# A change to a kernel

A Trainium2 kernel in raw Bass. Each change is traced through the code before it is run; then its result is given, and at the end why.

## The inputs

From the reference program:

~~~python
D_MODEL = 1024
BATCH = 1
SEQ = 128
DEPTH = 2
DEC_BATCH = 1
DEC_SEQ = 512
PAST_LEN = 128
GRID_W = 64
N_EVEN = (DEPTH + 1) // 2
N_ODD = DEPTH // 2
HA = 4
DKA = 128
DVA = 128
CHUNK_A = 64
HB = 4
DKB = 128
DVB = 128
CONV_K = 3
CHUNK_B = 64
HC = 16
KVH = 4
HD = 64
WINDOW = 128
QBLOCK = 128
ROPE_THETA = 10000.0
N_GROUPS = 4
EXPERTS_PER_GROUP = 4
N_EXPERTS = N_GROUPS * EXPERTS_PER_GROUP
TOP_K_IN_GROUP = 2
EXPERT_FF = 256
DN_ALPHA = (2 * DEPTH) ** 0.25
DN_BETA = (8 * DEPTH) ** -0.25
LN_EPS = 1e-5
EVEN_SPLIT_WIDTHS = (HA * DKA, HA * DKA, HA * DVA, HA * DVA, 4 * HA,
                     2 * HB * DKB + HB * DVB, HB * DVB, 2 * HB, 2 * HB)
EVEN_IN = sum(EVEN_SPLIT_WIDTHS)
EVEN_OUT = HA * DVA + HB * DVB
kernel_name = 'bidir_mlstm_deltanet_window_gqa_hmoe_step'
~~~

The reference program's inputs, by name, type and shape:

~~~text
x_prompt: float32 [1, 128, 1024]
x_sample: float32 [1, 512, 1024]
c: float32 [1, 1024]
c_ctx: float32 [1024]
state_mlstm_c: float32 [1, 1, 2, 4, 128, 128]
state_mlstm_n: float32 [1, 1, 2, 4, 128]
state_mlstm_m: float32 [1, 1, 2, 4]
state_delta: float32 [1, 1, 2, 4, 128, 128]
cache_k: float32 [1, 1, 4, 128, 64]
cache_v: float32 [1, 1, 4, 128, 64]
w_mod: float32 [2, 1024, 6144]
b_mod: float32 [2, 6144]
ln_g: float32 [2, 2, 1024]
ln_b: float32 [2, 2, 1024]
w_in_even: float32 [1, 1024, 4128]
mlstm_gate_b: float32 [1, 2, 2, 4]
mlstm_norm_g: float32 [1, 512]
delta_conv_w: float32 [1, 3, 1536]
delta_a_log: float32 [1, 2, 4]
delta_dt_bias: float32 [1, 2, 4]
delta_norm_g: float32 [1, 512]
w_out_even: float32 [1, 1024, 1024]
w_qkv_odd: float32 [1, 1024, 1536]
attn_sink: float32 [1, 16]
w_out_odd: float32 [1, 1024, 1024]
w_grp: float32 [2, 1024, 4]
b_grp: float32 [2, 4]
w_erouter: float32 [2, 4, 1024, 4]
b_erouter: float32 [2, 4, 4]
w_gate: float32 [2, 16, 1024, 256]
w_up: float32 [2, 16, 1024, 256]
w_down: float32 [2, 16, 256, 1024]
~~~

## The kernel

This version passes the check below. Parts that the changes do not touch are left out, as marked.

~~~python
import concourse.bass as bass
from concourse import mybir
from contextlib import ExitStack
import numpy as np
D = 1024
P = 128
KT = D // P
TILES = 5
T = TILES * P
LAT = T - P
HEADS = 4
HW = HEADS * P
DEPTH = 2
EVEN_IN = 4128
NEXP, GRP, EPG, FF = 16, 4, 4, 256
# ... lines 16 to 26 left out
BANKS = 8
PIECES = 4
GROUPS = [(l, q) for l in range(DEPTH) for q in range(3)]
SMALLS = 2456
# ... lines 31 to 36 stand in the diff
    m[C_ID] = p == f
    m[C_FLIP] = p + f == P - 1
# ... lines 39 to 47 left out
def masks():
# ... lines 49 to 51 left out
def iotas():
# ... lines 53 to 77 left out
DURING = ((), ((0, 0), (1, 0)), ((0, 1),), ((1, 1),), ((0, 2),))
def fills(stage, step):
# ... lines 80 to 86 stand in the diff
    piece = plan.get(stage, {}).get(step)
    return [("mod",) + piece] if piece else []
def pieces(stage):
    return [item for step in range(10) for item in fills(stage, step) if item[0] == "mod"]
def unit_fills(stage, step):
    out = []
    for item in fills(stage, step):
        if item[0] == "modT":
            out.append(item)
        elif item[3] == 0:
            out.append(("open",) + item[1:3])
# ... lines 98 to 103 stand in the diff
    out = [(("mod", 0, 0, j), j) for j in range(PIECES - 1)] + [(("in", "gates"), 3), (("mod", 0, 0, PIECES - 1), 3)]
    for n, name in enumerate(("qa", "ka", "va", "oa", "vd", "kd", "qd", "zb")):
# ... lines 106 to 112 stand in the diff
def unit_order():
    u = [("cT",)]
    u += [("convT",)]
    def hT(l, tiles):
        return [("hT", l, t, g) for t in tiles for g in range(2)]
# ... lines 118 to 142 left out
    def router(l):
        out = []
        for t in range(TILES + 1):
            if t < TILES:
                out += [("h2T", l, t, g) for g in range(2)]
            if t:
# ... lines 149 to 156 stand in the diff
    for t in range(TILES):
        u += out_tile(1, t)
    u += router(1)
    return u
def bank_plan(events):
    bank_of, occupant, last, pinned = {}, {}, [None] * BANKS, []
    units, at = [], 0
# ... lines 164 to 169 stand in the diff
            pinned.append(at)
# ... lines 171 to 175 left out
        if e[0] != "mod":
            while at in pinned:
                at = (at + 1) % BANKS
# ... lines 179 to 188 left out
        if e[0] != "mod":
            at = (at + 1) % BANKS
    return units, bank_of, occupant
def build(nc, ins, outs):
# ... lines 193 to 197 left out
    with ctx:
# ... lines 199 to 202 left out
        X = sb("X", [P, TILES, D])
        HT = sb("HT", [P, KT, T])
        SLOTS = sb("SLOTS", [P, NSLOT, SLOT])
        CST = sb("CST", [P, N_CONST, P])
        MB = sb("MB", [P, 3, P], mybir.dt.bfloat16)
        Z = sb("Z", [P, 6 * 2560])
# ... lines 209 to 222 left out
        PS = ctx.enter_context(nc.psum_tensor("PS", [P, BANKS, 512], f32))
        at = [0]
# ... lines 225 to 229 left out
        ident, flip, ones = CST[:, C_ID, :], CST[:, C_FLIP, :], CST[:, C_ONES, :]
        SCR = SLOTS[:, 2, :]
        PRE = Z[:, 12800:15360].rearrange("p (m t) -> p m t", m=4)
        BCF = BC[:, :, :].rearrange("p a b -> p (a b)")
        CN = Z[:, 12800:14864].rearrange("p (s u v) -> p s u v", s=2, u=2 * HEADS)
        SD = BCF[:, 2048:4096].rearrange("p (s u v) -> p s u v", s=2, u=2 * HEADS)
        csil = small(KT * 32)
        MODT = [small(KT * 4).rearrange("p (k j) -> p k j", k=KT) for _ in range(DEPTH)]
# ... lines 238 to 244 stand in the diff
        graw = small(TILES * 32).rearrange("p (t c) -> p t c", t=TILES)
        raw_at = at[0]
# ... lines 247 to 293 left out
        mask_in = SCR[:, 4 * P:7 * P].rearrange("p (n c) -> p n c", n=3)
# ... lines 295 to 376 left out
        NG = routing(1).bitcast(i32)
# ... lines 378 to 381 left out
        IOTA = small(73)
        STACK = IOTA[:, 41:73]
# ... lines 384 to 420 left out
        const_loaded = sem("const_loaded")
        x_loaded = sem("x_loaded")
# ... lines 423 to 425 left out
        unit_done = sem("unit_done")
        unit_out = sem("unit_out")
# ... lines 428 to 461 left out
        gain_loaded = sem("gain_loaded")
# ... lines 463 to 482 left out
        rows_gathered = [[sem(f"rows_gathered{l}_{n}") for n in range(3)] for l in range(DEPTH)]
        xt_done = sem("xt_done")
# ... lines 485 to 515 left out
        for item, slot in weight_loads():
# ... lines 517 to 528 left out
        def last_in_slot(n):
            return max(m for m in range(n) if slot_of(m) == slot_of(n))
# ... lines 531 to 537 stand in the diff
                s = slot_of(load_no[item] + j)
                count[s] += 16 * dmas_of(item)
                arrived_at[load_no[item] + j] = count[s]
        for item in (("in", "gates"), ("mod", 0, 0, PIECES - 1)):
# ... lines 542 to 564 left out
        def slot_cols(n, k, cols):
            item = item_of[n]
            if item == ("mod", 0, 0, 2):
                s = SLOTS[:, 2, 1024:5120]
            elif item == ("in", "gates"):
                s = SLOTS[:, 2, 5120:5376]
            else:
                s = SLOTS[:, slot_of(n), :] if slot_of(n) < NSLOT else Z
            return s[:, 0:k * cols].rearrange("p (k c) -> p k c", k=k)
        w_in = ins["w_in_even"][0].rearrange("(k p) n -> p k n", p=P)
        in_at = {"qa": 0, "ka": 512, "va": 1024, "oa": 1536, "qd": 2064, "kd": 2576, "vd": 3088, "zb": 3600}
# ... lines 576 to 582 stand in the diff
                        sp.wait_ge(ml_done[d], 1)
                    sp.dma_start(outs[2][0, 0].rearrange("d h k v -> k (d h) v"), CN[:, 0, :, 0:P]).then_inc(states_stored, 16)
                    sp.dma_start(outs[3][0, 0].rearrange("d h k -> k (d h)"), CN[:, 0, :, P],
                                 allow_slow_non_contiguous=True).then_inc(states_stored, 16)
                if item == ("wout", 0, 1):
# ... lines 588 to 591 left out
                                 allow_slow_non_contiguous=True).then_inc(states_stored, 16)
                    for d in range(2):
# ... lines 594 to 600 stand in the diff
                        sp.wait_ge(mod_done, pieces_before(*before[1:]) + 1)
                    elif first_moe <= m < first_moe + ETILES:
                        sp.wait_ge(down_done, m - first_moe + 1)
                    else:
                        sp.wait_ge(unit_done, unit_no[last_unit(item_of[m])] + 1)
# ... lines 606 to 608 left out
                if kind == "mod":
                    _, l, q, j = item
# ... lines 611 to 614 left out
                    sp.dma_start(slot_cols(n, 2, 2048), w[:, 2 * j:2 * j + 2, cols]).then_inc(a, 16)
                elif item == ("in", "gates"):
                    dst = slot_cols(n, KT, 32)
                    sp.dma_start(dst[:, :, 0:16], w_in[:, :, 2048:2064]).then_inc(a, 16)
                    sp.dma_start(dst[:, :, 16:32], w_in[:, :, 4112:4128]).then_inc(a, 16)
                elif kind == "in":
                    c = in_at[item[1]]
# ... lines 622 to 628 stand in the diff
                    sp.dma_start(slot_cols(n, KT, 512), w[:, :, c * 512:(c + 1) * 512]).then_inc(a, 16)
                elif kind == "wout":
                    _, l, c = item
                    w = ins["w_out_odd"][0].rearrange("(b s i d) n -> s d b i n", b=2, s=2, i=4)
                    for side in range(2):
                        for b in range(2):
                            sp.dma_start(slot_cols(n, KT, 512)[HD * side:HD * side + HD, 4 * b:4 * b + 4],
# ... lines 636 to 649 left out
            def sync_moe(l):
# ... lines 651 to 654 left out
                if l == 0:
                    sp.wait_ge(unit_done, unit_no[("modT", 1)] + 1)
# ... lines 657 to 667 left out
                for u in range(3):
                    sp.wait_ge(unit_done, unit_no[last_unit(item_of[last_in_slot(n0 + u)])] + 1)
# ... lines 670 to 687 left out
                count_ = sp.value_load(NG[0:1, 0:1], min_val=NEXP, max_val=ETILES)
# ... lines 689 to 697 left out
                with sp.Fori(0, TAIL) as j:
# ... lines 699 to 716 stand in the diff
            for t in range(TILES):
                sp.wait_ge(ln_done, 2 * TILES + t + 1)
                dst = outs[0][0] if t == 0 else outs[1][0, (t - 1) * P:t * P, :]
                sp.dma_start(dst, X[:, t, :]).then_inc(x_stored, 16)
            sp.wait_ge(x_stored, 16 * TILES)
        @block.gpsimd
        def _(pool):
# ... lines 724 to 740 left out
            pool.memset(eps[:, 1:2], 1e-6).then_inc(pool_const, 1)
# ... lines 742 to 748 stand in the diff
            pool.dma_start(CN[:, 1, :, P], ins["state_mlstm_n"][0, 0].rearrange("d h k -> k (d h)"),
                           allow_slow_non_contiguous=True).then_inc(state_loaded, 16)
            pool.dma_start(LNT[:, 0, :], ins["ln_g"][0, 1].rearrange("(k p) -> p k", p=P),
# ... lines 752 to 757 stand in the diff
                for d in range(2):
# ... lines 759 to 765 left out
                    pool.tensor_tensor(heads(mlb(d, 2)), values_one(tile_at(d, s)), col(w, P + 1), ALU.mult)\
# ... lines 767 to 773 stand in the diff
            def first_mask(j, d):
# ... lines 775 to 832 left out
            def pool_moe(l):
# ... lines 834 to 851 left out
                def spread(k, at_, u):
# ... lines 853 to 865 left out
                count_ = pool.value_load(NG[0:1, 0:1], min_val=NEXP, max_val=ETILES)
# ... lines 867 to 902 left out
                pool.wait_ge(rows_spread[l], 16 * count_)
# ... lines 904 to 911 left out
            pool.wait_ge(unit_out, unit_no[("qkv", 2, 0)] + 1)
# ... lines 913 to 924 left out
            residual_tiles(1)
# ... lines 926 to 939 stand in the diff
                return PS[:, bank_of[name], :]
            b = take(("cT",))
            act.activation(csil.rearrange("p (k v r) -> p k v r", k=KT, v=2),
                           b[:, 0:16].rearrange("p (v k) -> p k v", v=2).unsqueeze(3).to_broadcast([P, KT, 2, 16]),
                           ACT.Silu).then_inc(unit_out, 1)
            b = take(("convT",))
            act.activation(convw, b[:, 0:36], ACT.Copy).then_inc(unit_out, 1)
            def mod_out(l, q):
# ... lines 948 to 951 left out
                act.activation(MSUM[:, g % 2, :], b, ACT.Copy).then_inc(unit_out, 1)
                if q:
                    act.wait_ge(unit_out, unit_no[("mod", l, q)] + 1)
                    act.dma_start(mod_dram[l, 4 * q:4 * q + 4].rearrange("g v n -> (g v) n"), MSUM[0:P:16, g % 2, :])\
                        .then_inc(mod_stored, 16)
            def mod_columns(l):
                b = take(("modT", l)).rearrange("p (q m g v r) -> p m g q v r", q=4, m=2, g=2, v=2)
                for m in range(2):
                    i = act.activation(MODT[l][:, :, 2 * m:2 * m + 2].rearrange("p (g q) v -> p g q v", g=2), b[:, m, :, :, :, 0],
                                       ACT.Copy, bias=float(m))
                i.then_inc(unit_out, 1)
            def fill(stage, step):
                for item in fills(stage, step):
                    if item[0] == "modT":
                        mod_columns(item[1])
                    elif item[3] == PIECES - 1:
                        mod_out(*item[1:3])
            def modulate(l, t):
                v = min(t, 1)
                for g in range(2):
                    b = take(("hT", l, t, g))
                    for q in range(4):
                        k = 4 * g + q
                        i = act.activation(HT[:, k, t * P:(t + 1) * P], b[:, q * P:(q + 1) * P], ACT.Identity,
                                           bias=MODT[l][:, k, v:v + 1], scale=MODT[l][:, k, 2 + v:3 + v])
                    i.then_inc(unit_out, 1)
# ... lines 978 to 989 left out
            mod_columns(0)
            act.wait_ge(unit_out, unit_no[("modT", 0)] + 1)
            modulate(0, 0)
            for k in range(KT):
                b = take(("hTlat", k))
                act.activation(HT[:, k, P:T], b, ACT.Identity, bias=MODT[0][:, k, 1:2], scale=MODT[0][:, k, 3:4])\
# ... lines 996 to 1002 stand in the diff
            act.activation(zexp, zabs, ACT.Exp, scale=-1.0).then_inc(act_order, 1)
# ... lines 1004 to 1008 left out
            for d in range(2):
                b = take(("cs", d))
                act.activation(CS[:, 40 * d:40 * d + 40], b[:, 0:40], ACT.Copy).then_inc(unit_out, 1)
            b = take(("ce",))
            act.activation(CE, b[:, 0:80], ACT.Copy).then_inc(unit_out, 1)
            for name, dst in (("rowf", ROWF), ("rowi", ROWI)):
                for d in range(2):
                    for part, (a, e) in enumerate(((0, 512), (512, T))):
                        b = take((name, d, part))
                        act.activation(dst[:, d, a:e], b[0:4, 0:e - a], ACT.Copy).then_inc(unit_out, 1)
            feature_major("ka", KTR, P ** -0.5)
            b = take(("mcol", 0))
            act.activation(MC[:, 0:20], b[:, 0:20], ACT.Copy).then_inc(unit_out, 1)
            b = take(("mcol", 1))
            act.activation(rev, b[:, 0:20], ACT.Copy).then_inc(unit_out, 1)
            b = take(("mflip",))
            act.activation(MC[:, 20:40], b[:, 0:20], ACT.Copy).then_inc(unit_out, 1)
            b = take(("mvb",))
            act.activation(MVB, b[:, 0:56], ACT.Copy).then_inc(unit_out, 1)
            act.wait_ge(arg_ready, 1)
            act.activation(EX[:, :, :], ARG[:, :, :], ACT.Exp).then_inc(exp_ready, 1)
            for t in range(TILES):
                b = take(("tm", "va", t))
                act.activation(values_one(t)[:, :, 0:P], heads(b), ACT.Copy)
                act.activation(values_one(t)[:, :, P], CST[:, C_ONES, 0:HEADS], ACT.Copy).then_inc(unit_out, 1)
                fill("va", t)
            for t in range(TILES):
                b = take(("ktok", "a", t))
                act.activation(KTOK[:, t, :], b, ACT.Copy).then_inc(unit_out, 1)
# ... lines 1038 to 1073 left out
            for t in range(TILES):
                b = take(("vtok", t))
                act.activation(VTOK[:, t, :], b, ACT.Copy).then_inc(unit_out, 1)
# ... lines 1077 to 1080 left out
            for t in range(TILES):
                b = take(("ktok", "d", t))
                act.activation(KTOK[:, t, :], b, ACT.Copy).then_inc(unit_out, 1)
# ... lines 1084 to 1101 left out
            def first_product(j, n, d):
                act.wait_ge(dl_p1[d], 6 * j + n)
                if n < 6:
                    act.activation(P1S[d], by_head(PS[:, 2 * d, :]), ACT.Copy).then_inc(dl_p1s[d], 1)
# ... lines 1106 to 1108 left out
            def inverse_out(j, n, d):
                act.wait_ge(dl_x[d], 6 * j + n + 1)
                act.activation(XT[d, PAIRS[j]], by_head(PS[:, 2 * d + 1, :]), ACT.Copy).then_inc(dl_xs[d], 1)
# ... lines 1112 to 1125 left out
            for t in range(TILES):
                act.wait_ge(ya_done, t + 1)
                act.activation(HT[:, 0:4, t * P:(t + 1) * P], by_head(PS[:, t % 4, :]), ACT.Copy).then_inc(ya_out, 1)
# ... lines 1129 to 1150 left out
            def y_tile(t):
                b = take(("yB", t))
                act.activation(HT[:, 4:8, t * P:(t + 1) * P], by_head(b), ACT.Copy).then_inc(unit_out, 1)
            def out_tile(l, t):
                for n in range(2):
# ... lines 1156 to 1159 left out
                    act.activation(YO[n], b, ACT.Copy).then_inc(unit_out, 1)
# ... lines 1161 to 1166 left out
            def act_moe(l):
                for t in range(TILES + 1):
# ... lines 1169 to 1173 left out
                    if t:
                        b = take(("rtT", l, t - 1))
                        act.activation(RTS[:, (t - 1) % 2, :], b[:, 0:P], ACT.Copy).then_inc(unit_out, 1)
                b = take(("iota", l))
                act.activation(iota_row, b[:, 0:P], ACT.Copy).then_inc(unit_out, 1)
# ... lines 1179 to 1181 left out
                act.activation(RK, b[:, 0:160], ACT.Copy).then_inc(unit_out, 1)
# ... lines 1183 to 1191 left out
                def rows_out(i, u, q):
# ... lines 1193 to 1196 left out
                    act.activation(YE[:, u, 512:1024], PS[:, 6, :], ACT.Copy, scale=WSLOT[:, bass.ds(i, 1)]).then_inc(ye2_ready, 1)
                act.wait_ge(unit_out, unit_no[("tok", l)] + 1)
                act.wait_ge(routed, l + 1)
                count_ = act.value_load(NG[0:1, 0:1], min_val=NEXP, max_val=ETILES)
# ... lines 1201 to 1229 left out
            def scale_rows(l, t):
                act.wait_ge(ln_shift, TILES * l + t + 1)
                act.activation(X[:, t, :], X[:, t, :], ACT.Identity, scale=lnr[:, t:t + 1], bias=lnb[:, t:t + 1])\
                    .then_inc(ln_scaled, 1)
            act_moe(0)
            act.wait_ge(unit_out, unit_no[("modT", 1)] + 1)
            def take_qkv(n, t):
                b = take(("qkv", n, t))
                if n < 2:
                    act.activation(QR[:, t, 512 * n:512 * n + 512], b, ACT.Copy, scale=HD ** -0.5).then_inc(unit_out, 1)
                else:
                    act.activation(KD[:, t, :, :], b[:, 0:256].rearrange("p (g i) -> p g i", g=KVH), ACT.Copy)
                    act.activation(V[:, t, :], b[:, 256:512], ACT.Copy).then_inc(unit_out, 1)
            act.wait_ge(rotated, 1)
# ... lines 1244 to 1252 stand in the diff
                for r in range(2):
                    b = take(("kT", t, r))
                    act.activation(KTT[r][:, :, t * P:(t + 1) * P], b.rearrange("p (g c) -> p g c", g=KVH), ACT.Copy)\
# ... lines 1256 to 1269 left out
            def take_transposed(n):
# ... lines 1271 to 1274 left out
                act.activation(PTB[:, n % 4, 0:w], PS[:, 4 + n % 2, 0:w], ACT.Copy).then_inc(pt_out, 1)
# ... lines 1276 to 1289 left out
            for t in range(TILES):
                scale_rows(1, t)
        @block.vector
        def _(dve):
            count = {}
            def done(i, s=dve_order):
                count[s.name] = count.get(s.name, 0) + 1
# ... lines 1297 to 1303 stand in the diff
            dve.wait_ge(pool_const, 7)
# ... lines 1305 to 1407 left out
            def gated(y, g):
                for t in range(TILES):
                    v = y[:, t, :]
                    done(tt(heads(v), heads(v), col(rstd[:, 4 * t:4 * t + 4], P), ALU.mult))
                    done(tt(v, v, GAIN[:, g, :], ALU.mult))
# ... lines 1413 to 1419 stand in the diff
                    dve.wait_ge(unit_out, unit_no[("fm", name, m, 1)] + 1)
# ... lines 1421 to 1423 left out
                    for a, e in ((0, P), (P, T)):
# ... lines 1425 to 1612 left out
            def dve_moe(l):
                done(dve.tensor_copy(UPIB, CST[:, C_UPI, :]))
                done(dve.tensor_copy(ONESB, ones))
                dve.wait_ge(unit_done, unit_no[("rt", l)] + 1)
# ... lines 1617 to 1652 left out
                dve.wait_ge(unit_out, unit_no[("rank", l)] + 1)
# ... lines 1654 to 1696 left out
                dve.wait_ge(unit_done, unit_no[("tok", l)] + 1)
# ... lines 1698 to 1726 left out
                def hidden(i, u):
                    dve.wait_ge(ht_done, i + (ETILES * l + 1))
                    dve.tensor_copy(HID[:, u], PS[:, 7, 0:256].rearrange("p (m c) -> p m c", m=2)).then_inc(ht_out, 1)
# ... lines 1730 to 1736 left out
                count_ = dve.value_load(NG[0:1, 0:1], min_val=NEXP, max_val=ETILES)
                for i in range(6):
# ... lines 1739 to 1745 left out
                    hidden(i, i % 3)
                    if i < TILES:
                        scaled_residual(i)
                with dve.Fori(2, MAIN) as j:
                    for u in range(3):
                        gated_values(3 * j + u, u)
                        rows_out(3 * j + (u - 1), (u - 1) % 3, j + (u - 1) // 3)
# ... lines 1753 to 1760 stand in the diff
                        u = (NEXP + v) % 3
                        with dve.If(3 * j + (NEXP + v) < count_):
                            gated_values(3 * j + (NEXP + v), u)
                            hidden(3 * j + (NEXP + v), u)
# ... lines 1765 to 1809 left out
            for t in range(1, TILES):
                dve.wait_ge(unit_out, unit_no[("qkv", 2, t)] + 1)
                done(rotate(KD[:, t, :, :], KVH, t), rotated)
            for n in range(2):
                for t in range(TILES):
                    dve.wait_ge(unit_out, unit_no[("qkv", n, t)] + 1)
# ... lines 1816 to 1855 left out
        def _(pe):
            def begin(name):
                if occupant[name] is not None:
                    pe.wait_ge(unit_out, occupant[name] + 1)
                return PS[:, bank_of[name], :]
            def out_of(name):
                pe.wait_ge(unit_out, unit_no[name] + 1)
            def weights(item):
# ... lines 1864 to 1870 stand in the diff
            pe.transpose(b[:, 0:36], convrow, CST[0:36, C_ID, 0:36]).then_inc(unit_done, 1)
            def mod_piece(l, q, j):
                b = begin(("mod", l, q)) if j == 0 else PS[:, bank_of[("mod", l, q)], :]
                n = load_no[("mod", l, q, j)]
                pe.wait_ge(slot_arrived[slot_of(n)], arrived_at[n])
                w = slot_cols(n, 2, 2048)
                if j == 0:
                    for g in range(4):
                        pe.matmul(b[32 * g:32 * g + 32, :], CST[0:4, C_ID, g:g + 1].to_broadcast([4, 32]),
                                  SLOTS[0:4, slot_of(n), 4096:4608], start=True, stop=False)
                last = PIECES - 1
                for k in range(2):
                    for g in range(4):
# ... lines 1884 to 1908 stand in the diff
                    for h in range(2):
                        b = begin(("fm", name, m, h))
                        for k in range(KT):
                            i = pe.matmul(b[:, 0:320], w[:, k, m * P:(m + 1) * P], HT[:, k, 320 * h:320 * h + 320],
                                          start=(k == 0), stop=(k == KT - 1))
                        i.then_inc(unit_done, 1)
                    fill(name, m)
                    if m == 0 and first is not None:
                        first()
            def token_major(name, first=None, before=None):
                w, s = weights(("in", name))
                for t in range(TILES):
# ... lines 1921 to 1926 left out
                    i.then_inc(unit_done, 1)
                    fill(name, t)
                    if t == 0 and first is not None:
                        first()
            def head_transposes(name, src):
                for t in range(TILES):
                    b = begin(name + (t,))
                    for h in range(HEADS):
# ... lines 1935 to 1962 stand in the diff
            for d in range(2):
                b = begin(("cs", d))
                pe.matmul(b[:, 0:40], CST[:, (C_UPI, C_LOI)[d], :], LF[:, 40 * d:40 * d + 40], start=True, stop=True)\
                    .then_inc(unit_done, 1)
            b = begin(("ce",))
            pe.matmul(b[:, 0:80], ones, LF, start=True, stop=True).then_inc(unit_done, 1)
            for name, src, c in (("rowf", v8(LF), 0), ("rowi", raw4, 0)):
                for d in range(2):
                    for part, steps in enumerate((range(4), range(4, 5))):
# ... lines 1972 to 1974 left out
                        i.then_inc(unit_done, 1)
            feature_major("ka")
            for d in range(2):
# ... lines 1978 to 1981 left out
                i.then_inc(unit_done, 1)
            b = begin(("mflip",))
            out_of(("mcol", 1))
            pe.matmul(b[:, 0:20], flip, rev, start=True, stop=True).then_inc(unit_done, 1)
            b = begin(("mvb",))
            pe.wait_ge(mex_ready, 1)
            pe.matmul(b[:, 0:56], CST[0:4, C_ONES, :], MEX[0:4, :], start=True, stop=True).then_inc(unit_done, 1)
# ... lines 1989 to 2039 left out
            def square_sums(name, first):
                for m in range(4):
                    for h in range(2):
                        b = begin(("ssq", name, m, h))
                        pe.wait_ge(sq_ready, first + m + 1)
                        pe.matmul(b[:, 0:320], ones, SQ[:, m, 320 * h:320 * h + 320], start=True, stop=True)\
                            .then_inc(unit_done, 1)
# ... lines 2047 to 2109 left out
            def start_inverse(j, d):
# ... lines 2111 to 2114 left out
                pe.matmul(by_head(b), ident, CM[d][0], start=False, stop=True).then_inc(dl_p2[d], 1)
# ... lines 2116 to 2199 left out
            def y_tile(nth, t):
# ... lines 2201 to 2204 left out
                i.then_inc(unit_done, 1)
            def out_tile(l, t):
                for n in range(2):
                    w, _ = weights(("wout", l, n))
# ... lines 2209 to 2211 left out
                    i.then_inc(unit_done, 1)
                    fill(f"out{l}", 2 * t + n)
            y_tile(0, 0)
            out_of(("yB", 0))
            for t in range(TILES):
                if t + 1 < TILES:
# ... lines 2218 to 2223 stand in the diff
                    out_of(("rtT", l, t))
                    if t == 0:
                        begin(("rt", l))
                    return pe.matmul(scores_at[:, 20 * t:20 * t + 20], RTS[:, t % 2, :], STACK[:, 0:20], start=True, stop=True)
                for t in range(TILES + 1):
                    if t < TILES:
                        pe.wait_ge(h2_ready, TILES * l + t + 1)
                        for g in range(2):
# ... lines 2232 to 2234 left out
                            i.then_inc(unit_done, 1)
                    if t:
# ... lines 2237 to 2239 left out
                        for k in range(KT):
                            g = 32 * (k % 4)
                            i = pe.matmul(b[g:g + 32, 0:P], RW32[k], H2T[:, k, (t - 1) * P:t * P], start=(k < 4), stop=(k >= 4))
                        i.then_inc(unit_done, 1)
                    if t > 1:
                        logits(t - 2)
# ... lines 2246 to 2253 stand in the diff
                    pe.matmul(b[:, 16 * (t + 1):80].rearrange("p (t e) -> p t e", e=16), ONESB,
# ... lines 2255 to 2260 stand in the diff
                i.then_inc(unit_done, 1)
                out_of(("tok", l))
                n0 = load_no[("moe", l)]
# ... lines 2264 to 2281 left out
                def hidden(i, u):
                    pe.wait_ge(hid_ready, i + (ETILES * l + 1))
                    for m in range(2):
                        x = pe.transpose(PS[:, 7, m * P:(m + 1) * P], HIDR[:, u, m * P:(m + 1) * P], ident)
                    x.then_inc(ht_done, 1)
                def down(i, u, first=False):
                    pe.wait_ge(ht_out, i + (ETILES * l + 1))
                    w = SLOTS[:, u, 4096:6144].rearrange("p (k c) -> p k c", k=2)
                    for h in range(2):
                        if not first and not h:
                            pe.wait_ge(ye2_ready, i + ETILES * l)
                        for m in range(2):
# ... lines 2294 to 2299 stand in the diff
                    transposes(i + 1, (i + 1) % 3, (i + 1) // 3)
                    if i:
                        down(i - 1, i - 1, i == 1 and not l)
                    hidden(i, i)
                pe.wait_ge(routed, l + 1)
                count_ = pe.value_load(NG[0:1, 0:1], min_val=NEXP, max_val=ETILES)
# ... lines 2306 to 2317 left out
                with pe.Fori(0, TAIL) as j:
                    for v in range(3):
                        i = 3 * j + (NEXP + v)
                        u = (NEXP + v) % 3
                        with pe.If(i < count_):
                            gate_up(i, u, j + (NEXP + v) // 3)
                            transposes(3 * j + (NEXP + v + 1), (u + 1) % 3, j + (NEXP + v + 1) // 3)
                            hidden(i, u)
                            down(i, u)
                        with pe.Else():
                            pe.wait_ge(xt_done, 3 * j + (NEXP + v + 1 + (ETILES + 1) * l))
                            pe.sem_inc(xt_done, 1)
                            for moved in (gu_done, ht_done, down_done):
# ... lines 2331 to 2336 stand in the diff
                w, _ = weights(("qkv", n))
                b = begin(("qkv", n, t))
                out_of(("hT", 1, t, 1))
                for k in range(KT):
                    i = pe.matmul(b, HT[:, k, t * P:(t + 1) * P], w[:, k, :], start=(k == 0), stop=(k == KT - 1))
                i.then_inc(unit_done, 1)
# ... lines 2343 to 2349 stand in the diff
                    fill(f"qkv{n}", t)
            out_of(("qkv", 2, 0))
            for t in range(TILES + 1):
# ... lines 2353 to 2356 left out
                for r in range(2):
# ... lines 2358 to 2361 left out
                    i.then_inc(unit_done, 1)
            for t in range(TILES):
                for g in range(2):
# ... lines 2365 to 2368 left out
                    i.then_inc(unit_done, 1)
# ... lines 2370 to 2448 left out
    arrays, ins = {}, {}
# ... lines 2450 to 2452 left out
        ins[name] = nc.dram_tensor(f"in_{name}", a.shape, _mybir.dt.from_np(a.dtype), kind="ExternalInput").ap()
# ... lines 2454 to 2458 left out
~~~

## The check

Each version is built for the chip and then run in the instruction-level simulator with its race detector on. The run must end, and the outputs must be finite and agree with the reference within bounds. A version can fail by a data race, a semaphore race, a deadlock, NaN or inf, wrong values, a read of memory that it has not written, or a refusal by the build. The simulator fills memory that was never written with NaN and refuses most reads of bytes that still belong to an earlier tile.

## Change 1, to the kernel above

~~~diff
--- before.py
+++ after.py
@@ -31,6 +31,7 @@
 C_ID, C_FLIP, C_UPI, C_LOI, C_ONES = range(5)
 C_LEV = (5, 12)
 N_CONST = 19
+FIRST_CONST = 5
 def constants():
     p, f = np.meshgrid(np.arange(P), np.arange(P), indexing="ij")
     m = np.zeros((N_CONST, P, P), np.float32)
@@ -80,7 +81,7 @@
     plan = {"qa": {2: (0, 1, 0)}, "ka": {0: (0, 1, 1), 2: (0, 1, 2)}, "va": {2: (0, 1, 3)},
             "oa": {2: (0, 2, 0)}, "vd": {2: (0, 2, 1)}, "kd": {2: (0, 2, 2)}, "qd": {2: (0, 2, 3)},
             "out0": {1: (1, 0, 0), 3: (1, 0, 1), 5: (1, 0, 2), 7: (1, 0, 3)},
-            "qkv2": {0: (1, 1, 0), 2: (1, 1, 1), 4: (1, 1, 2)}, "qkv0": {1: (1, 1, 3), 3: (1, 2, 0)},
+            "join": {0: (1, 1, 0)}, "qkv2": {1: (1, 1, 1), 3: (1, 1, 2)}, "qkv0": {1: (1, 1, 3), 3: (1, 2, 0)},
             "qkv1": {0: (1, 2, 1), 1: (1, 2, 2), 3: (1, 2, 3)}}
     if (stage, step) == ("out0", 8):
         return [("modT", 1)]
@@ -98,6 +99,8 @@
         elif item[3] == PIECES - 1:
             out.append(item[0:3])
     return out
+def rows_ahead(t):
+    return ((0,), (1, 2), (3,), (4,), ())[t]
 def weight_loads():
     def mod(name, slot):
         return [(piece, slot) for piece in pieces(name)]
@@ -106,7 +109,7 @@
         out += [(("in", name), (n + 1) % 2)] + mod(name, n % 2)
     out += [(("wout", 0, 0), 0), (("wout", 0, 1), 1)] + mod("out0", 2)
     out += [(("moe", 0), 0)]
-    out += [(("qkv", 2), 1), (("qkv", 0), 2)] + mod("qkv2", 0) + [(("qkv", 1), 0)] + mod("qkv0", 1) + mod("qkv1", 1)[0:1] + mod("qkv1", 2)[1:]
+    out += mod("join", 0) + [(("qkv", 2), 1)] + mod("qkv2", 0)[0:1] + [(("qkv", 0), 2)] + mod("qkv2", 0)[1:] + [(("qkv", 1), 0)] + mod("qkv0", 1) + mod("qkv1", 1)[0:1] + mod("qkv1", 2)[1:]
     out += [(("wout", 1, 0), 1), (("wout", 1, 1), 2)]
     out += [(("moe", 1), 0)]
     return out
@@ -149,8 +152,9 @@
                 out.append(("rtT", l, t - 1))
         return out + [("iota", l), ("rt", l), ("rank", l), ("tok", l)]
     u += router(0)
+    u += unit_fills("join", 0)
     u += [x for n in (2, 0, 1) for t in range(TILES)
-          for x in (hT(1, range(2) if t == 0 else range(t + 1, min(t + 2, TILES))) if n == 2 else [])
+          for x in (hT(1, rows_ahead(t)) if n == 2 else [])
           + [("qkv", n, t)] + unit_fills(f"qkv{n}", t)]
     u += [("kT", t, r) for t in range(TILES + 1) for r in range(2)]
     u += [("qT", t, g) for t in range(TILES) for g in range(2)]
@@ -164,6 +168,8 @@
     for e in events:
         if e == ("tm", "oa", 0):
             at = 0
+        if e == ("open", 1, 1):
+            at = BANKS - 1
         if e[0] == "h2T" and e[2:] == (0, 0):
             open_bank = ("rt", e[1])
             bank_of[open_bank], occupant[open_bank] = at, last[at]
@@ -238,7 +244,7 @@
         convw = small(36)
         MSUM = SLOTS[:, 0, 5120:6144].rearrange("p (b c) -> p b c", b=2)
         GAIN = SLOTS[:, 1, 4608:5632].rearrange("p (g c) -> p g c", g=2)
-        GATEST = Z[0:32, 7680:7680 + T]
+        GATEST = Z[:, 7680:7680 + T]
         SG = [SLOTS[:, 0, 4608:5120], SLOTS[:, 1, 5632:6144]]
         SQ = SCR[:, 0:2560].rearrange("p (m t) -> p m t", m=4)
         NRM = SCR[:, 2560:5120].rearrange("p (m t) -> p m t", m=4)
@@ -531,7 +537,7 @@
         def dmas_of(item):
             if item == ("in", "gates") or item[0:2] == ("wout", 1):
                 return 2 if item[0] == "in" else 4
-            return 3 if item[0] == "moe" else 2 if item[0] == "mod" and item[3] == 0 else 1
+            return 3 if item[0] == "moe" else 2 if item[0] == "qkv" or item[0] == "mod" and item[3] == 0 else 1
         arrived_at, count = {}, [0] * (NSLOT + 1)
         for item in loads:
             for j in range(ETILES if item[0] == "moe" else 1):
@@ -576,7 +582,7 @@
         block = ctx.enter_context(nc.Block())
         @block.sync
         def _(sp):
-            def load(item):
+            def load(item, halves=range(2)):
                 n = load_no[item]
                 if item == pieces("vd")[0]:
                     for d in range(2):
@@ -594,7 +600,7 @@
                         sp.wait_ge(dl_xs[d], 7 * TILES)
                 elif item == pieces("out0")[0]:
                     sp.wait_ge(yb_var, TILES)
-                elif n > PIECES:
+                elif n > PIECES and 0 in halves:
                     m = last_in_slot(n)
                     before = item_of.get(m)
                     if before and before[0] == "mod" and before[3] < PIECES - 1:
@@ -622,7 +628,9 @@
                     sp.dma_start(slot_cols(n, KT, 512), w_in[:, :, c:c + 512]).then_inc(a, 16)
                 elif kind == "qkv":
                     w = ins["w_qkv_odd"][0].rearrange("(k p) n -> p k n", p=P)
-                    sp.dma_start(slot_cols(n, KT, 512), w[:, :, item[1] * 512:(item[1] + 1) * 512]).then_inc(a, 16)
+                    for h in halves:
+                        k = slice(4 * h, 4 * h + 4)
+                        sp.dma_start(slot_cols(n, KT, 512)[:, k], w[:, k, item[1] * 512:(item[1] + 1) * 512]).then_inc(a, 16)
                 elif kind == "wout" and item[1] == 0:
                     _, l, c = item
                     w = ins["w_out_even"][0].rearrange("(k p) n -> p k n", p=P)
@@ -699,18 +707,21 @@
                     for v in range(3):
                         load_extra(j, v)
                 return count_
-            def load_rows(l, count_):
+            def load_rows(l, count_, behind_two=None):
                 sp.wait_ge(rows_spread[l], 16 * count_)
                 for t in range(TILES):
                     for c in range(2):
                         a = c * T + t * P
                         sp.dma_start(YT[c][:, t, :], yg_dram[a:a + P, :]).then_inc(y_loaded[t], 16)
+                    if t == 1 and behind_two is not None:
+                        behind_two()
             spread = sync_moe(0)
             later = loads[loads.index(("moe", 0)) + 1:-1]
             load(later[0])
-            load_rows(0, spread)
+            load(later[1], (0,))
+            load_rows(0, spread, lambda: load(later[1], (1,)))
             load_router(1)
-            for item in later[1:]:
+            for item in later[2:]:
                 load(item)
             spread = sync_moe(1)
             load_rows(1, spread)
@@ -742,7 +753,7 @@
             pool.memset(lcoef, -1.0).then_inc(pool_const, 1)
             pool.memset(CN[:, 0], 0.0).then_inc(pool_const, 1)
             pool.memset(SD[:, 0], 0.0).then_inc(pool_const, 1)
-            pool.wait_ge(x_loaded, 32)
+            pool.wait_ge(x_loaded, 64)
             pool.wait_ge(unit_done, unit_no[("mod", 0, 0)] + 1)
             pool.dma_start(CN[:, 1, :, 0:P], ins["state_mlstm_c"][0, 0].rearrange("d h k v -> k (d h) v")).then_inc(state_loaded, 16)
             pool.dma_start(SD[:, 1], ins["state_delta"][0, 0].rearrange("d h k v -> k (d h) v")).then_inc(state_loaded, 16)
@@ -752,6 +763,7 @@
                            allow_slow_non_contiguous=True).then_inc(lnt_loaded, 16)
             pool.dma_start(LNT[:, 1, :], ins["ln_b"][0, 1].rearrange("(k p) -> p k", p=P),
                            allow_slow_non_contiguous=True).then_inc(lnt_loaded, 16)
+            pool.dma_start(CST[:, FIRST_CONST:N_CONST, :], ins["consts"][:, FIRST_CONST:N_CONST, :]).then_inc(gain_loaded, 16)
             pool.dma_start(GAIN[:, 0, :], ins["mlstm_norm_g"][0].partition_broadcast(P)).then_inc(gain_loaded, 16)
             pool.dma_start(GAIN[:, 1, :], ins["delta_norm_g"][0].partition_broadcast(P)).then_inc(gain_loaded, 16)
             for s in range(TILES):
@@ -767,7 +779,7 @@
                         .then_inc(ml_vw[d], 1)
             pool.wait_ge(var_ready, 1)
             pool.tensor_tensor(rstd, st20, half, ALU.pow).then_inc(rstd_ready, 1)
-            pool.wait_ge(gain_loaded, 32)
+            pool.wait_ge(gain_loaded, 48)
             for t in range(TILES):
                 pool.wait_ge(unit_out, unit_no[("tm", "zb", t)] + 1)
                 pool.tensor_tensor(ZG[t], ZG[t], by_head(GAIN[:, 1, :]), ALU.mult).then_inc(gate_scaled, 1)
@@ -926,14 +938,14 @@
             pool_moe(1)
         @block.scalar
         def _(act):
-            act.dma_start(CST[:, :, :], ins["consts"]).then_inc(const_loaded, 16)
+            act.dma_start(CST[:, 0:FIRST_CONST, :], ins["consts"][:, 0:FIRST_CONST, :]).then_inc(const_loaded, 16)
             act.dma_start(cin[0:8, :], ins["c_ctx"].rearrange("(k p) -> k p", p=P)).then_inc(const_loaded, 16)
             act.dma_start(cin[8:16, :], ins["c"][0].rearrange("(k p) -> k p", p=P)).then_inc(const_loaded, 16)
             act.dma_start(convrow, ins["delta_conv_w"][0].rearrange("j (m p) -> (j m) p", p=P)).then_inc(const_loaded, 16)
-            act.dma_start(IOTA, ins["iotas"]).then_inc(const_loaded, 16)
-            act.dma_start(mask_in, ins["masks"]).then_inc(const_loaded, 16)
             act.dma_start(X[:, 0, :], ins["x_prompt"][0]).then_inc(x_loaded, 16)
             act.dma_start(X[:, 1:TILES, :], ins["x_sample"][0].rearrange("(t p) n -> p t n", p=P)).then_inc(x_loaded, 16)
+            act.dma_start(IOTA, ins["iotas"]).then_inc(x_loaded, 16)
+            act.dma_start(mask_in, ins["masks"]).then_inc(x_loaded, 16)
             def take(name):
                 n = unit_no[name]
                 act.wait_ge(unit_done, n + 1)
@@ -996,7 +1008,7 @@
                     .then_inc(unit_out, 1)
             for h in range(2):
                 b = take(("gatesT", h))
-                act.activation(GATEST[:, 320 * h:320 * h + 320], b[0:32, 0:320], ACT.Copy).then_inc(unit_out, 1)
+                act.activation(GATEST[:, 320 * h:320 * h + 320], b[:, 0:320], ACT.Copy).then_inc(unit_out, 1)
             b = take(("gates",))
             act.activation(graw, b[:, 0:32 * TILES].rearrange("p (t c) -> p t c", t=TILES), ACT.Copy).then_inc(unit_out, 1)
             act.wait_ge(gate_abs, 1)
@@ -1244,9 +1256,12 @@
             for n in (2, 0, 1):
                 for t in range(TILES):
                     if n == 2:
-                        for a in (range(2) if t == 0 else range(t + 1, min(t + 2, TILES))):
+                        if t == 0:
+                            scale_rows(0, 0)
+                        for a in rows_ahead(t):
+                            modulate(1, a)
+                        for a in rows_ahead(t + 1) if t + 1 < TILES else ():
                             scale_rows(0, a)
-                            modulate(1, a)
                     take_qkv(n, t)
                     fill(f"qkv{n}", t)
             for t in range(TILES + 1):
@@ -1297,7 +1312,7 @@
                 i.then_inc(s, 1)
                 dve.wait_ge(s, count[s.name])
             tt, ts, stt = dve.tensor_tensor, dve.tensor_scalar, dve.scalar_tensor_tensor
-            dve.wait_ge(const_loaded, 96)
+            dve.wait_ge(x_loaded, 64)
             done(dve.tensor_copy(MB[:, :, :], mask_in), masks_ready)
             dve.wait_ge(unit_out, unit_no[("gates",)] + 1)
             dve.wait_ge(small_loaded, 64)
@@ -1413,7 +1428,7 @@
                     dve.wait_ge(unit_out, unit_no[("tm", "oa", t)] + 1)
                     done(tt(v, v, SG[t % 2], ALU.mult), gate_used)
             dve.wait_ge(rstd_ready, 1)
-            dve.wait_ge(gain_loaded, 32)
+            dve.wait_ge(gain_loaded, 48)
             gated(YA, 0)
             def conv(name, dst, g, first):
                 for m in range(4):
@@ -1753,8 +1768,8 @@
                         hidden(3 * j + u, u)
                 i = NEXP - 1
                 gated_values(i, i % 3)
+                hidden(i, i % 3)
                 rows_out(i - 1, (i - 1) % 3, (i - 1) // 3)
-                hidden(i, i % 3)
                 rows_out(i, i % 3, i // 3)
                 with dve.Fori(0, TAIL) as j:
                     for v in range(3):
@@ -1864,7 +1879,7 @@
                 n = load_no[item]
                 pe.wait_ge(slot_arrived[slot_of(n)], arrived_at[n])
                 return slot_cols(n, KT, 32 if item == ("in", "gates") else 512), slot_of(n)
-            pe.wait_ge(const_loaded, 96)
+            pe.wait_ge(const_loaded, 64)
             b = begin(("cT",))
             pe.transpose(b[:, 0:16], cin, CST[0:16, C_ID, 0:16]).then_inc(unit_done, 1)
             b = begin(("convT",))
@@ -1884,25 +1899,27 @@
                         i = pe.matmul(b[32 * g:32 * g + 32, :], csil[:, 32 * (2 * j + k):32 * (2 * j + k) + 32],
                                       w[:, k, 512 * g:512 * g + 512], start=False, stop=(j == last and k == 1))
                 i.then_inc(unit_done if j == last else mod_done, 1)
-            def mod_columns(l):
+            def mod_columns(l, finished=1):
                 g = GROUPS.index((l, 0))
                 b = begin(("modT", l))
                 out_of(("mod", l, 0))
                 for q in range(4):
                     i = pe.transpose(b[:, q * P:(q + 1) * P], MSUM[:, g % 2, q * P:(q + 1) * P], ident)
-                i.then_inc(unit_done, 1)
+                i.then_inc(unit_done, finished)
             def fill(stage, step):
                 for item in fills(stage, step):
                     if item[0] == "modT":
                         mod_columns(item[1])
                     else:
                         mod_piece(*item[1:])
+            def row_transposes(l, t, g):
+                b = begin(("hT", l, t, g))
+                for q in range(4):
+                    i = pe.transpose(b[:, q * P:(q + 1) * P], X[:, t, (4 * g + q) * P:(4 * g + q + 1) * P], ident)
+                return i
             def transposes_of_x(l, t):
                 for g in range(2):
-                    b = begin(("hT", l, t, g))
-                    for q in range(4):
-                        i = pe.transpose(b[:, q * P:(q + 1) * P], X[:, t, (4 * g + q) * P:(4 * g + q + 1) * P], ident)
-                    i.then_inc(unit_done, 1)
+                    row_transposes(l, t, g).then_inc(unit_done, 1)
             def feature_major(name, first=None):
                 w, s = weights(("in", name))
                 for m in range(4):
@@ -1935,28 +1952,37 @@
                         i = pe.transpose(b[:, h * P:(h + 1) * P], src[:, h, t * P:(t + 1) * P], ident)
                     i.then_inc(unit_done, 1)
             out_of(("cT",))
-            for j in range(PIECES):
-                mod_piece(0, 0, j)
-            mod_columns(0)
-            pe.wait_ge(x_loaded, 32)
-            transposes_of_x(0, 0)
-            for k in range(KT):
+            def later_rows(k):
                 b = begin(("hTlat", k))
                 for t in range(1, TILES):
                     i = pe.transpose(b[:, (t - 1) * P:t * P], X[:, t, k * P:(k + 1) * P], ident)
-                i.then_inc(unit_done, 1)
-            out_of(("hTlat", KT - 1))
+                return i
+            for j in range(PIECES - 1):
+                mod_piece(0, 0, j)
+            pe.wait_ge(x_loaded, 64)
+            ahead = 4
+            for g in range(2):
+                row_transposes(0, 0, g)
+            for k in range(ahead):
+                later_rows(k)
+            mod_piece(0, 0, PIECES - 1)
+            mod_columns(0, 1 + 2 + ahead)
+            for k in range(ahead, KT):
+                later_rows(k).then_inc(unit_done, 1)
             w, s = weights(("in", "gates"))
             for h in range(2):
                 b = begin(("gatesT", h))
                 for k in range(KT):
-                    i = pe.matmul(b[0:32, 0:320], w[:, k, :], HT[:, k, 320 * h:320 * h + 320],
-                                  start=(k == 0), stop=(k == KT - 1))
+                    g = k % 4
+                    if h == 0:
+                        out_of(("hTlat", k))
+                    i = pe.matmul(b[32 * g:32 * g + 32, 0:320], w[:, k, :], HT[:, k, 320 * h:320 * h + 320],
+                                  start=(k < 4), stop=(k >= 4))
                 i.then_inc(unit_done, 1)
             b = begin(("gates",))
             out_of(("gatesT", 1))
             for t in range(TILES):
-                i = pe.transpose(b[:, 32 * t:32 * t + 32], GATEST[:, t * P:(t + 1) * P], CST[0:32, C_ID, 0:32])
+                i = pe.matmul(b[:, 32 * t:32 * t + 32], GATEST[:, t * P:(t + 1) * P], STACK, start=True, stop=True)
             i.then_inc(unit_done, 1)
             feature_major("qa")
             pe.wait_ge(gate_lf, 1)
@@ -2218,6 +2244,9 @@
                     y_tile((0, 2, 3, 1, 4)[t + 1], t + 1)
                 out_of(("yB", t))
                 out_tile(0, t)
+            def keep_running(b, n):
+                for _ in range(n):
+                    pe.matmul(b, ones, CST[:, 0:4, :].rearrange("p n c -> p (n c)"), start=True, stop=True)
             def pe_moe(l):
                 scores_at = PS[:, bank_of[("rt", l)], :]
                 def logits(t):
@@ -2246,8 +2275,9 @@
                 b = begin(("iota", l))
                 pe.matmul(b[:, 0:P], IOTA[:, 29:30].to_broadcast([P, P]), ident, start=True, stop=True).then_inc(unit_done, 1)
                 logits(TILES - 1).then_inc(unit_done, 1)
+                b = begin(("rank", l))
+                keep_running(b, 5)
                 pe.wait_ge(chosen, 2 * l + 2)
-                b = begin(("rank", l))
                 pe.matmul(b[:, 0:80], UPIB, HALL, start=True, stop=False)
                 for t in range(TILES - 1):
                     later = TILES - 1 - t
@@ -2255,6 +2285,7 @@
                               HALL[:, 16 * t:16 * t + 16].unsqueeze(1).to_broadcast([P, later, 16]), start=False, stop=False)
                 pe.matmul(b[:, 80:160], ONESB, HALL, start=False, stop=True).then_inc(unit_done, 1)
                 b = begin(("tok", l))
+                keep_running(b, 11)
                 pe.wait_ge(slots_ready, l + 1)
                 for n in range(2 * TILES):
                     i = pe.matmul(b[:, 0:5 * ETILES], HOTL[:, n, :], HOTT[:, n, :, :].rearrange("p v i -> p (v i)"), start=(n == 0), stop=(n == 2 * TILES - 1))
@@ -2294,6 +2325,7 @@
                             x = pe.matmul(PS[:, 5 + h, :], HID[:, u, m, :], w[:, m, 512 * h:512 * h + 512],
                                           start=(m == 0), stop=(m == 1))
                     x.then_inc(down_done, 1)
+                keep_running(PS[:, 0, :], 6)
                 transposes(0, 0, 0)
                 for i in range(3):
                     gate_up(i, i, 0, True)
@@ -2331,6 +2363,8 @@
                                 pe.wait_ge(moved, 3 * j + (NEXP + v + ETILES * l))
                                 pe.sem_inc(moved, 1)
             pe_moe(0)
+            fill("join", 0)
+            keep_running(begin(("hT", 1, 0, 0)), 6)
             pe.wait_ge(ye_ready, ETILES)
             pe.wait_ge(ye2_ready, ETILES)
             def qkv_product(n, t):
@@ -2343,7 +2377,7 @@
             for n in (2, 0, 1):
                 for t in range(TILES):
                     if n == 2:
-                        for a in (range(2) if t == 0 else range(t + 1, min(t + 2, TILES))):
+                        for a in rows_ahead(t):
                             pe.wait_ge(ln_scaled, a + 1)
                             transposes_of_x(1, a)
                     qkv_product(n, t)
~~~

### Trace

1. Hunks in order.
- FIRST_CONST = 5.
- Plan: piece (1,1,0) moves to a new stage "join". (1,1,1) and (1,1,2) go to qkv2 steps 1 and 3.
- `rows_ahead`; the load order; the unit order; bank 7 forced at ("open",1,1).
- GATEST on 128 partitions.
- qkv loads become 2 DMAs, with `halves`; SP load order changes.
- x_loaded 64, const_loaded 64, gain_loaded 48; CST split in two.
- ACT copies 128 gate rows; ACT scale/modulate order changes.
- DVE: `hidden` of tile 15 moves before `rows_out` of tile 14.
- PE: `mod_columns` increments by `finished`; rows transposed ahead; gates on four quadrants plus STACK; `keep_running` in four places; the join piece.

2. Do the startup counts agree? const_loaded gets CST[0:5], two cin and convrow: 4·16 = 64. x_loaded gets X0, X1..4, IOTA and mask_in: 64. PE uses STACK and X after `pe.wait_ge(x_loaded, 64)`, and DVE reads mask_in after its own 64. ident, flip, ones, UPI and LOI are indices 0..4, inside the first DMA. Levels 5..18 arrive under gain_loaded with two GAIN DMAs, 3·16 = 48. The printed waits are full totals. Uses of the levels lie in omitted lines; the printed Pool and DVE waits precede the delta stage.

3. Is unit_done consistent? `ahead` = 4. The two hT groups and hTlat 0..3 carry no increment. Piece 3 adds 1 for ("mod",0,0), then `mod_columns(0, 1 + 2 + ahead)` adds 7, covering modT, two hT and four hTlat. hTlat 4..7 add one each. PE matmuls complete in program order, as the Trainium skill's TensorE page states, so the 7 is no early signal. The skill's overview says compute semaphores step by 1, while `then_inc` takes a count; no printed rule refuses 7.

4. Can an early `begin` block? With cT 0, convT 1, mod 2 and modT 3, hT takes 4 and 5, and hTlat 6, 7, 0, 1. The occupants are none, none, cT and convT, which ACT drains first. hTlat 4 would need the mod bank, and it comes after the piece. No cycle.

5. Gates: `start=(k < 4)` opens each quadrant g = 0..3 once, and k = 4..7 adds into the same quadrant. Zero regions are per bank × quadrant, so no partial is lost. STACK has 32 columns (41:73); summing the quadrants needs p%32 == c there. Its contents are omitted, though RTS uses columns 0:20 in the same way. For h = 0, `out_of(("hTlat", k))` guards each k, and h = 1 inherits all eight.

6. Loads: later[0] is ("mod",1,1,0), later[1] is qkv2, and `later[2:]` starts at (1,1,1). Half 1 skips the slot wait, but half 0 took it on the same SP stream. `dmas_of` gives 2, so arrived_at needs both halves. (1,1,1) into slot 0 waits for mod_done of (1,1,0), which PE issues at join before the row loop. No cycle.

7. Row order on ACT: scale 0, modulate 0, scale 1 and 2, take (2,0); then modulate 1 and 2, scale 3, take; modulate 3, scale 4, take; modulate 4, take. PE for t = 1 waits ln_scaled 2 and 3, both produced before ACT takes (2,0). The unit order uses the same `rows_ahead`. It agrees.

8. `keep_running` in the rank bank: `begin` waits for its occupant, and the later `start=True` clears the bank's bits, so columns 80:160 still overwrite. The tok bank is alike. Bank 0 before `transposes(0, 0, 0)` follows `out_of(("tok", l))`. These hold.

9. Now the DVE swap. Printed main order: `gated_values(3 * j + u, u)`, `rows_out(3 * j + (u - 1), ...)`, then `hidden(3 * j + u, u)`. What protects bank 5? PE `down(i)` writes `PS[:, 5 + h, :]` after only two waits: ht_out ≥ i+1 and ye2_ready ≥ i. ye2_ready is incremented by ACT on its read of `PS[:, 6, :]`. The other half, bank 5, goes by its pairing to DVE's `rows_out`, whose body is omitted; `ye_ready` is a separate semaphore that `down` does not wait for. In the old order ht_out of tile i came after `rows_out(i-1)` on DVE, so it also freed bank 5.

10. Run i = 15, l = 0. PE has finished down(14) and signals ht_done for 15. DVE now does `hidden(15)`, and ht_out becomes 16. Only then does it start `rows_out(14)`, reading bank 5. ACT reads bank 6 for tile 14 and ye2_ready becomes 15. PE `down(15)` now has ht_out ≥ 16 and ye2_ready ≥ 15 and writes bank 5 at h = 0. Could ACT's omitted lines 1193 to 1196 wait for DVE? PE waiting for ye_ready and ye2_ready separately after `pe_moe(0)` suggests two independent readers. No printed line orders DVE's read of tile 14 with this write, and the PSUM page makes a same-bank write and read by two engines a collision.

11. A second place: after `pe_moe(0)`, `keep_running(begin(("hT", 1, 0, 0)), 6)` writes bank 0 before the ye_ready and ye2_ready waits. Forcing 7 for mod (1,1) puts hT(1,0,0) at 0. `begin` knows only unit occupants, yet the expert loop also seems to use bank 0 for `transposes`. The last trip transposes tile i+1 although no gate_up for it follows, so a copy of that surplus tile may still be reading. The bodies are omitted, so this stays possible. Bank 7 for the join piece is safe: every `down` waited ht_out for its tile.

12. Weighing: counts, loads, gates and row order hold. The swap removes the only printed order between DVE's bank-5 read of tile 14 and PE's write of tile 15. It is met in layer 0, ahead of the bank-0 filler. The forecast is a data race in PSUM, with the doubt resting on ACT's omitted waits.

Verdict before the run: it fails with a data race (chance of passing: 36 in 100).

### Result

The version failed with a data race.

~~~text
PsumBankConflict: PSUM bank conflict (core 0): PE WRITE(PS) and the earlier Activation READ(PS) both use PSUM bank 0, partitions 0-31, and nothing orders them: the earlier instruction is Activation instruction #535 and engine PE is only synchronized with Activation instructions through #534.
Prior Instruction I-2884 : ACT Activation wait:S[xt_done]>=R[Activation_tmp_2881] out=[dt.float32@Z_set+5120:[[15360, 128], [1, 512]]] in=[dt.float32@PS_set:[[4096, 128], [1, 512]], 0, 1, 0] func=ActivationFunctionType.Copy 
Current Instruction I-10464 :  PE Matmult wait:S[unit_out]>=156 out=[dt.float32@PS_set:[[4096, 128], [1, 512]]] in=[dt.float32@CST_set:[[2432, 128], [1, 512]], dt.float32@CST_set+512:[[2432, 128], [1, 128]]] start_tensor_calc=True stop_tensor_calc=True tile_size=(128, 128) tile_position=(0, 0) 
~~~

## Trying a fix

Step 11 found this fault: the PE write of bank 0, waiting only for unit_out ≥ 156, is the join filler. Activation #535, waiting on xt_done, is likely the surplus-tile copy. PE's knowledge ends at #534, so the filler must follow the `ye2_ready` wait.

~~~diff
--- before.py
+++ after.py
@@ -2365,7 +2365,7 @@
             pe_moe(0)
             fill("join", 0)
-            keep_running(begin(("hT", 1, 0, 0)), 6)
             pe.wait_ge(ye_ready, ETILES)
             pe.wait_ge(ye2_ready, ETILES)
+            keep_running(begin(("hT", 1, 0, 0)), 6)
             def qkv_product(n, t):
                 w, _ = weights(("qkv", n))
~~~

The last `rows_out` raises `ye2_ready` on ACT. PE knows ACT only through #534, so that unwaited instruction likely comes after #535, and the full count orders the copy before the filler. No count changes, and neither wait depends on the filler, so no deadlock is added. The filler still precedes the `ln_scaled` wait. The remaining risk is a fault hidden later, in the row order, the qkv loads or layer 1. Chance of passing: 82 in 100.

The patched version passed the check.

The run confirms that the filler behind both waits clears the reported pair. The patch cures the fault, and gives up only the filler's overlap with the wait for the last expert work. That the full `ye2_ready` count follows the Copy rests on left-out ACT lines. The filler was moved behind both waits at once, so the run bears out, in the simulator, that the two together order it behind the Copy, and not that `ye2_ready` alone does. The patched version was not run on a chip. The other hunks were not tested alone.

## Why change 1 failed

The deciding rule is in the message and in the Trainium skill's PSUM page: two engines must not touch one bank and quadrant together. `begin` waits only for `occupant[name]`, and `bank_plan` tracks units, while the expert loop uses bank 0 outside that plan. Before the change, PE's first write after `pe_moe(0)` came behind `ye_ready`, `ye2_ready` and a wait on `ln_scaled`. On a chip an overlap raises `PSUM_COLLISION` and can corrupt the read (not run).

The trace in hindsight. The forecast of a data race in PSUM was right, but mainly by a wrong cause: steps 9, 10 and 12 chose DVE's `hidden` before `rows_out` and bank 5. Step 11 had the real pair, bank 0 included, but left it "possible".

Step 12 is false where it says "It is met in layer 0, ahead of the bank-0 filler". The report names bank 0, and the patched version keeps the swap and passes, so the checker reports no bank-5 race there. Steps 9 and 10 rested on left-out bodies of `rows_out` and on a guess from two semaphores.

Recounted: 64, 64 and 48 hold, the increments of 1 and 7 cover eight units, and the `ln_scaled` waits 2 and 3 are right. The passing run settles for the checker that the increment of 7 is accepted and that the outputs, with the gates taken through the product with STACK, are within bounds.

To carry over. When a PSUM write, even a filler matmul, is added ahead of existing waits, check that the wait inside the bank helper also covers users of that bank outside its plan, such as a hand-numbered expert loop; otherwise the write needs a wait that follows the last such use, or a bank that is known to be free.
